# A change to a kernel

A Trainium2 kernel in raw Bass. Each change is traced through the code before it is run; then its result is given, and at the end why.

## The inputs

From the reference program:

~~~python
D_MODEL = 1024
BATCH = 1
SEQ = 256
DEPTH = 1
GRID_W = 64
CTX_LEN = 256
EPS = 1e-6
DN_HEADS = 4
DN_DK = 128
DN_DV = 128
DN_KEY = DN_HEADS * DN_DK
DN_VAL = DN_HEADS * DN_DV
DN_CONV = 3
CHUNK = 64
SC_WIDTH = 512
SC_CONV = 3
FN_GROUPS = 4
FN_GROUP_DIM = 128
FN_WIDTH = FN_GROUPS * FN_GROUP_DIM
N_BRANCH = 3
D_FF = ((8 * D_MODEL // 3 + 255) // 256) * 256
IN_SIZES = (2 * DN_KEY + DN_VAL, DN_VAL, 4 * DN_HEADS, 3 * SC_WIDTH, FN_WIDTH)
N_IN = 2 * DN_KEY + DN_VAL + DN_VAL + 4 * DN_HEADS + 3 * SC_WIDTH + FN_WIDTH
DEPTH_2 = 2
HEAD_DIM = 64
ROPE_BASE = 10000.0
CHUNK_2 = 128
D_RET = D_MODEL // 2
D_MLSTM = D_MODEL // 2
H_RET = D_RET // HEAD_DIM
H_MLSTM = D_MLSTM // HEAD_DIM
CONV_W = 3
AB_IN = 4 * D_RET + 4 * D_MLSTM + 4 * H_MLSTM
AB_SPLITS = tuple(int(s) for s in np.cumsum([D_RET] * 4 + [D_MLSTM] * 4))
H_ATTN = D_MODEL // HEAD_DIM
H_KV = 4
GQA_G = H_ATTN // H_KV
WINDOW = 128
BLK = 128
ATTN_IN = D_MODEL + 2 * H_KV * HEAD_DIM
def setup_inputs(seed=0):
    out = dict(first_inputs(seed))
    for name, value in second_inputs(seed + 1).items():
        if name != "x":
            out[name + "_2"] = value
    return out
def setup_inputs(seed=0):
    import zlib
    import numpy as np
    out = dict(_drawn_inputs(seed))
    spreads = {}
    factors = {'ctx': 12.032,
     'c_ctx': 20.693,
     'norm1_g': 6.198,
     'dn_a_log': 2.978,
     'dn_onorm_g': 35.307,
     'b_gate': 8.0,
     'norm2_g': 8.0,
     'final_g': 2.683,
     'norm_w_2': 5.555,
     'ret_norm_w_2': 8.0,
     'mlstm_conv_b_2': 64.0,
     'mlstm_norm_w_2': 46.26,
     'attn_q_norm_w_2': 21.458,
     'attn_k_norm_w_2': 8.0,
     'attn_sink_2': 8.0}
    for name, (base, spread) in spreads.items():
        noise = np.random.default_rng([zlib.crc32(name.encode()), seed]).standard_normal(out[name].shape)
        drawn = base * np.exp(spread * noise) if base else spread * noise
        out[name] = jnp.asarray(drawn.astype(out[name].dtype))
    for name, factor in factors.items():
        out[name] = (out[name] * factor).astype(out[name].dtype)
    return out
~~~

## The kernel

This version passes the check below. Parts that the changes do not touch are left out, as marked.

~~~python
import numpy as np
import concourse.bass as bass
import concourse.mybir as mybir
F32 = mybir.dt.float32
F32R = mybir.dt.float32r
ALU = mybir.AluOpType
ACT = mybir.ActivationFunctionType
AX = mybir.AxisListType
P = 128
D = 1024
KD = D // P
L = 256
T = 2 * L
# ... lines 14 to 16 left out
FF = ((8 * D // 3 + 255) // 256) * 256
KF = FF // P
BANKS = 8
RAW = 3
# ... lines 21 to 27 stand in the diff
LV = 7
MOD_LEVELS = (1, 3, 5)
SMALL = {}
_n = 0
for _name, _w in (("cvec", 32), ("bmod", 144), ("gain", 48), ("fing", 8), ("bgate", 24), ("dconv", 36),
# ... lines 33 to 35 left out
    SMALL[_name] = (_n, _n + _w)
# ... lines 37 to 44 left out
CALL, NCALL = _columns((("ident", P), ("mean_d", P), ("ones", P), ("mean_128", P), ("mean_64", P), ("big_f", P),
                        ("big_b", P)))
# ... lines 47 to 54 stand in the diff
ALL_POOL = ("z", "scc", "sx", "sb", "fn", "mg", "mv", "mo")
def make_plan():
    tile, chunks, entries, entry_of, fences = {}, [], [], {}, []
    def add(*key):
        tile[key] = len(tile)
    def chunk(name, i):
        chunks.append({"name": name, "i": i, "last": None, "entries": []})
    def direct(keys):
        for key in keys:
            add(*key)
        chunks[-1]["last"] = len(tile) - 1
    def entry(words, keys):
        c = chunks[-1]
# ... lines 68 to 73 left out
        entries.append({"chunk": len(chunks) - 1, "off": off, "words": words, "by": by, "nth": nth})
    def split(name, i, keys, words=KD * P):
        chunk(name, i)
# ... lines 77 to 80 left out
    def load(name, i, keys):
        chunk(name, i)
# ... lines 83 to 88 left out
    def by_token(name, i, keys):
        chunk(name, i)
# ... lines 91 to 97 left out
    mods = [0]
    def mod(count=1):
        for _ in range(count):
            n = mods[0]
            if n < MODS:
                chunk("mod", n)
                direct([("modrow", n)])
# ... lines 105 to 110 stand in the diff
        add("sp", name)
    def ffn(name, early=None):
        for g, (k0, nk) in enumerate(GROUPS):
            if g == 2 and early:
                norm(early)
            for j in range(k0, k0 + nk):
                if j == 0:
                    load("ffn_in" + name, 0, [("fa" + name, 0), ("fb" + name, 0)])
                    mod()
                    spread({"0": "a2", "1": "b2", "2": "c2"}[name])
                    mod(1 if name == "0" else 2)
                    use([("fa" + name, 0), ("fb" + name, 0)])
                else:
# ... lines 124 to 130 stand in the diff
    for _ in range(MODS_FIRST):
        mod()
        if mods[0] == MODS_FIRST - 1:
# ... lines 134 to 140 stand in the diff
        split("w_in", j, [(what, i), (what, i + 1)])
        if j >= 8:
# ... lines 143 to 148 stand in the diff
        if g == 0:
            add("l2s", 7)
# ... lines 151 to 155 left out
    for b, (gate, y) in enumerate((("g1", "ysc"), ("g2", "yfn"))):
        if b:
# ... lines 158 to 163 stand in the diff
    fence()
    for s in range(NC + 1):
        two, past = (2 * s, 2 * s + 1), (2 * s - 2, 2 * s - 1)
        if s < NC:
            for n in two:
# ... lines 169 to 177 stand in the diff
                add("V", n)
            for n in past:
# ... lines 180 to 218 left out
    for j in range(2):
        chunk("w_dn_out", j)
        direct([("ydn", 4 * j + i) for i in range(4)])
# ... lines 222 to 225 left out
    norm("a2")
# ... lines 227 to 362 left out
def build(nc, dram, out):
    tile, chunks, entries, entry_of, fences = make_plan()
# ... lines 365 to 367 left out
    def sb(name, shape, at=None, dt=F32):
        n = int(np.prod(shape[1:]))
        start = words[0] if at is None else at
        assert start + n <= limit, (name, start + n, limit)
        if at is None:
            words[0] += n
        return nc.alloc_sbuf_tensor_at(name, list(shape), dt, offset=base + 4 * start)
    raw = [sb(f"raw{i}", [P, SLOT]) for i in range(RAW)]
# ... lines 376 to 385 left out
    mods = sb("mods", [P, 3, 48, 2])
    coef = sb("coef", [P, 6, KD, 2])
# ... lines 388 to 401 left out
    arena = words[0]
    def S(name):
        a, b = SMALL[name]
        return small[:, a:b]
# ... lines 406 to 420 left out
    a2 = arena + 12288
    cb = sb("cb", [P, 3, 520], a2)
    cy = sb("cy", [P, 2, 520], a2 + 1560)
    vT = sb("vT", [P, 4, T], a2 + 2600)
    scb = sb("scb", [P, 4, L], a2 + 4648)
    scy = sb("scy", [P, 4, L], a2 + 5672)
    fnT = sb("fnT", [P, 4, L], a2 + 4648)
    fch = sb("fch", [P, 2, 4, 2, P], a2)
    fy = sb("fy", [P, 4, L], a2 + 6696)
    sgate = sb("sgate", [P, KD, L], a2 + 2600)
    rows = sb("rows", [P, 4, T], arena + 8192)
# ... lines 432 to 434 left out
    B = {name: sb("d_" + name, [P, 2, 4, CH], a2 + 1024 * i) for i, name in enumerate(DB)}
# ... lines 436 to 440 left out
    Tmc = sb("d_Tmc", [P, 2, 4, 64], a2 + 1024 * DB.index("Tm"))
    TTc = sb("d_TTc", [P, 2, 4, 64], a2 + 1024 * DB.index("Tm") + 512)
    Yc = sb("d_Yc", [P, 2, 4, 64], a2 + 1024 * DB.index("Y"))
# ... lines 444 to 449 stand in the diff
    zsave = sb("zsave", [P, 4, L], h_at - 4096)
# ... lines 451 to 526 left out
    landed = [nc.alloc_semaphore(f"landed{i}") for i in range(RAW)]
# ... lines 528 to 533 left out
    def sem(name):
        if name not in named:
            named[name] = nc.alloc_semaphore(name)
        return named[name]
    def full(eng, *key):
        eng.wait_ge(psum_full, tile[key] + 1)
    def evacuated(eng, *key):
        eng.wait_ge(bank_free[tile[key] % BANKS], tile[key] // BANKS + 1)
    def bank(*key):
        return ps[:, tile[key] % BANKS, :]
    def free(ins, *key):
# ... lines 545 to 550 stand in the diff
        x = entries[e]
        return raw[x["chunk"] % RAW][:, x["off"]:x["off"] + x["words"]]
# ... lines 553 to 562 left out
    def linker(eng, who, s):
        def link(ins):
            own[who] += 1
            ins.then_inc(s, 1)
            eng.wait_ge(s, own[who])
# ... lines 568 to 572 left out
    def softplus_act(act, link, name, r, midway=None):
# ... lines 574 to 581 left out
        V = nc.vector
# ... lines 583 to 593 left out
        V = nc.vector
# ... lines 595 to 603 left out
    HALF = (slice(0, 64), slice(64, P))
    def groups_of(name):
        return {"a2": (2, 3), "b1c": (0, 1), "c2": (2, 3)}.get(name, (0, 1, 2, 3))
# ... lines 607 to 618 left out
    def _(sp):
        sp.dma_start(small[:, 0:NSMALL], dram["small"]).then_inc(sem("small_in"), 16)
        sp.dma_start(call[:], dram["const_all"]).then_inc(sem("small_in"), 16)
        sp.dma_start(res_c[:], dram["ctx"]).then_inc(sem("x_in"), 16)
        sp.dma_start(res_l[:], dram["x"]).then_inc(sem("x_in"), 16)
        for n, ch in enumerate(chunks):
            if n >= RAW:
# ... lines 626 to 633 stand in the diff
                sp.dma_start(c1[:], dram["const_1"]).then_inc(sem("c1_in"), 16)
            if (ch["name"], ch["i"]) == ("ffn_in0", 0):
                full(sp, "ydn", KD - 1)
                sp.dma_start(res_c[:], dram["ctx_2"]).then_inc(sem("ctx2_in"), 16)
                sp.dma_start(c2[:], dram["const_2"]).then_inc(sem("ctx2_in"), 16)
            if (ch["name"], ch["i"]) == ("w_at", 0):
                full(sp, "fo1", 3 * KD - 1)
                sp.dma_start(window[:], dram["window"]).then_inc(sem("window_in"), 16)
        evacuated(sp, "fo2", 3 * KD - 1)
        sp.dma_start(out, res_l[:]).then_inc(sem("stored"), 16)
        sp.wait_ge(sem("stored"), 16)
    @block.gpsimd
    def _(pool):
        link = linker(pool, "pool", pool_own)
# ... lines 648 to 655 left out
        for key in (("g1", 7), ("g2", 7)):
# ... lines 657 to 729 left out
    def _(pe):
# ... lines 731 to 742 left out
        def slot(name, i):
# ... lines 744 to 746 left out
            assert (chunks[n]["name"], chunks[n]["i"]) == (name, i), (chunks[n], name, i)
            chunk_no[0] += 1
            chunk_landed(pe, n)
            return raw[n % RAW]
        def dense(key, xh, xl, nk, cols, before=None):
# ... lines 752 to 784 left out
        def hdense(key, cols, first=None):
            out_cols = ALL if cols == ALL else slice(0, L)
            dense(key, lambda k: h_hi[:, k, cols], lambda k: h_lo[:, k, cols], KD, out_cols,
                  (lambda k: pe.wait_ge(sem(first + "_h"), k + 1)) if first else None)
        modn = [0]
        def mod_one():
# ... lines 791 to 794 left out
            if n < MODS:
                w = slot("mod", n)
# ... lines 797 to 803 stand in the diff
                close(ins)
            if 0 < n <= MODS:
# ... lines 806 to 810 left out
        def mod(count=1):
            for _ in range(count):
                mod_one()
# ... lines 814 to 828 left out
        def spread(name):
            pe.wait_ge(sem(name + "_rc"), 1)
            b = begin("sp", name)
# ... lines 832 to 848 left out
        def group_spread(key, src, heads=1):
            b = begin(*key)
            for g in range(4):
                rows = (slice(0, P),) if heads == 1 else HALF
                for e, h in enumerate(rows):
# ... lines 854 to 888 left out
        def ffn(nm, norm_name, halves, early=None, after=None):
            cols = slice(T - L * halves, T)
            xh, xl = lambda k: h_hi[:, k, cols], lambda k: h_lo[:, k, cols]
            for g, (k0, nk) in enumerate(GROUPS):
                if g == 2 and early:
                    norm(early)
                for j in range(k0, k0 + nk):
                    if j == 0:
                        mod()
                        spread(norm_name)
                        mod(1 if nm == "0" else 2)
                        dense_pair([("fa" + nm, 0), ("fb" + nm, 0)], xh, xl, cols, norm_name)
                    else:
                        for what in ("fa", "fb"):
# ... lines 903 to 909 stand in the diff
                    if g == 2 and after:
# ... lines 911 to 913 left out
        for _ in range(MODS_FIRST):
            mod()
# ... lines 916 to 925 stand in the diff
        for what in ("z", "scc", "sx", "sb", "fn"):
# ... lines 927 to 971 left out
        for br, (gate, y, src) in enumerate((("g1", "ysc", scy), ("g2", "yfn", fy))):
            for m in range(KD):
                hdense((gate, m), LAT)
# ... lines 975 to 1041 left out
        for s in range(NC):
            two = (2 * s, 2 * s + 1)
# ... lines 1044 to 1052 stand in the diff
                b = begin("X0T", n)
                for i in hh:
# ... lines 1055 to 1107 left out
                    ins = nc.tensor.matmul(b[near, 64 * i:64 * i + 64], B["A"][far, d, i, near],
                                           B["TT"][far, d, i, far], start=True, stop=True)
# ... lines 1110 to 1414 left out
    def _(act):
        link = linker(act, "act", act_own)
        A = nc.scalar.activation
        eps = S("eps")
        modn = [0]
        def hi(e):
            x = entries[e]
            if x["off"] == 0:
                chunk_landed(act, x["chunk"])
# ... lines 1424 to 1427 left out
        def mod(count=1):
            for _ in range(count):
                n = modn[0]
                modn[0] += 1
# ... lines 1432 to 1437 stand in the diff
            ins.then_inc(sem(name + "_sq"), 1)
# ... lines 1439 to 1451 left out
        def shift(name, nidx, nm_res):
            lay, sec = nidx // 2, 3 * (nidx % 2)
            for k in range(KD):
                act.wait_ge(sem(name + "_mul"), k + 1)
                for r, cc in nm_res:
                    v = 0 if r is res_l else 1
                    ins = A(h_hi[:, k, cc], hraw[:, k % 4, cc], ACT.Identity,
                            bias=mods[:, lay, 8 * sec + k, v:v + 1])
                ins.then_inc(sem(name + "_hi"), 1)
        def decay(d, n):
            if d + n == 0:
                act.wait_ge(sem("ctx2_in"), 32)
            if n < 8:
                A((Wd if d == 0 else Wb)[:, 4 * (n % 2) + n // 2, :], K2("dist_f" if d == 0 else "dist_b"), ACT.Exp,
                  scale=S("lgb")[:, 8 * d + n:8 * d + n + 1])
            else:
                A(QD[:, d, n - 8, :], K2("pos_f" if d == 0 else "pos_b"), ACT.Exp,
                  scale=S("lgp")[:, 2 * (n - 8) + d:2 * (n - 8) + d + 1])
        CT, LT = (res_c, slice(0, L)), (res_l, slice(L, T))
        def final_squares(k):
            A(sqh[:, k, L:T], res_l[:, k, :], ACT.Square)
            A(sqh[:, k, 0:L], res_l[:, k, :], ACT.Square, scale=S("fing")[:, k:k + 1]).then_inc(sem("b1_sq"), 1)
        def ffn(nm, halves, early=None, after=None):
            c0 = T - L * halves
            for g, (k0, nk) in enumerate(GROUPS):
# ... lines 1477 to 1480 left out
                for j in range(k0, k0 + nk + 1):
                    if g == 2 and early and j == k0 + 1:
                        full(act, "sp", early)
                        free(A(rstdc[:], bank("sp", early)[:, 0:L], ACT.Copy), "sp", early)
                    if j < k0 + nk:
                        ahead("fa" + nm, j)
                        full(act, "fa" + nm, j)
                        if j >= 4:
# ... lines 1489 to 1495 stand in the diff
                        A(gh[:, i - k0, c0:T], sil[:, i % 4, c0:T], ACT.Copy).then_inc(sem("g_hi" + nm), 1)
                for m in range(KD):
                    ahead("fo" + nm, KD * g + m, depth=min(SPLIT, KD * (3 - g) + 2 - m))
                    if nm == "0" and g < 2 and m < 6:
                        decay(g, 2 * m)
                        decay(g, 2 * m + 1)
                    if g == 2 and after == "c1":
                        behind(after, m, lambda k: ("fo" + nm, 2 * KD + k), (CT, LT))
# ... lines 1504 to 1509 left out
        A(S("cvec"), S("cvec"), ACT.Silu).then_inc(sem("cst_ready"), 1)
# ... lines 1511 to 1517 left out
        for m in range(13):
# ... lines 1519 to 1529 left out
            if m >= 1:
# ... lines 1531 to 1533 left out
                if not 4 <= i < 8:
                    A(dst[:, 0:L], cy[:, i % 2, 0:L], ACT.Silu)
# ... lines 1536 to 1542 stand in the diff
        A(rows[0:64, 0, :], bank("ba", 0)[0:64, :], ACT.Identity, bias=S("dtb")[0:64, :]).then_inc(sem("dsp_x"), 1)
        A(RM[64:P, :], bank("ba", 0)[64:P, :], ACT.Sigmoid)
        ahead("z", 0)
        free(A(tiny[:, 0:1], S("alog"), ACT.Exp), "ba", 0)
        softplus_act(act, link, "dsp", rows[0:64, :, :], lambda: ahead("z", 1))
        m = 0
        for what in ("z", "scc", "sx", "sb", "fn"):
            for i in range(4):
# ... lines 1551 to 1557 left out
                    A(sqr[:, m % 2, cc], qk[:, m, cc], ACT.Square).then_inc(sem("l2_sq"), 1)
                ahead(what, i)
# ... lines 1560 to 1565 stand in the diff
                elif what == "fn":
                    full(act, "fn", i)
# ... lines 1568 to 1575 left out
        ahead("g1", 0)
# ... lines 1577 to 1597 left out
        for gate, off, dst in (("g1", 8, gate0), ("g2", 16, sgate)):
            for m in range(8):
                ahead(gate, m)
                full(act, gate, m)
                free(A(dst[:, m, :], bank(gate, m)[:, 0:L], ACT.Sigmoid, bias=S("bgate")[:, off + m:off + m + 1]),
                     gate, m)
        def open_gate(m, how=ACT.Sigmoid):
            full(act, "g0", m)
            free(A(ogate[:, m, :], bank("g0", m)[:, 0:L], how, bias=S("bgate")[:, m:m + 1]), "g0", m)
        def decay_exp(s, d):
# ... lines 1608 to 1610 left out
            A(E2[s % 2][:, d], E2[s % 2][:, d], ACT.Exp, scale=-1.0).then_inc(sem("D"), 1)
# ... lines 1612 to 1618 left out
        for s in range(NC):
# ... lines 1620 to 1628 left out
                A(eGl(s, d), GRb[:, d, :, end], ACT.Exp).then_inc(sem("eGl"), 1)
            for d in range(2):
# ... lines 1631 to 1639 stand in the diff
                for d in range(2):
                    n = 2 * s + d
# ... lines 1642 to 1680 left out
        for k in range(KD):
            evacuated(act, "ydn", k)
            A(mgh[:, k, :], merged[:, k, :], ACT.Copy).then_inc(sem("mg_hi"), 1)
        mod(2)
        for m in range(KD):
            ahead("wo", m, depth=min(SPLIT, KD + 2 - m))
            behind("a2", m, lambda k: ("wo", k), (LT,))
        root("a2")
# ... lines 1689 to 1698 left out
        A(rfin[:], bank("sp", "b1")[:, L:T], ACT.Copy).then_inc(sem("fin_copied"), 1)
# ... lines 1700 to 1745 left out
        def conv_silu(m):
            dst = lq[:, m, :] if m < 4 else lk[:, m - 4, :]
            act.wait_ge(sem("mconv_sum"), m + 1)
            A(dst.rearrange("p (r w) -> p r w", r=2),
              cy2[:, m % 2, 0:2 * (L + 1)].rearrange("p (r w) -> p r w", r=2)[:, :, 0:L], ACT.Silu,
              bias=S("mcb")[:, m:m + 1]).then_inc(sem("mconv_done"), 1)
# ... lines 1752 to 1771 left out
        A(scr[0:64, 0, :], scr[0:64, 1, :], ACT.Identity, bias=S("gatef")[0:64, :]).then_inc(sem("mlf_x"), 1)
# ... lines 1773 to 1905 left out
    def _(dve):
        link = linker(dve, "dve", dve_own)
        V = nc.vector
# ... lines 1909 to 1916 left out
        def mod(count=1):
            for _ in range(count):
                n = modn[0]
                modn[0] += 1
# ... lines 1921 to 1927 stand in the diff
                    link(V.tensor_reduce(mods[:, lay, 2 * c:2 * c + 2, :], parts, AX.X, ALU.add))
                    free(V.tensor_tensor(mods[:, lay, 2 * c:2 * c + 2, :], mods[:, lay, 2 * c:2 * c + 2, :], bias,
                                         ALU.add), "modcol", n)
                    if c in (7, 19):
                        evacuated(dve, "modcol", n)
                        i = 2 * lay + (c == 19)
                        sec = 1 if c == 7 else 4
# ... lines 1935 to 1940 stand in the diff
            V.reciprocal(rc[rows_n, :], rc[rows_n, :]).then_inc(sem(name + "_rc"), 1)
        def norm(name, idx, halves):
            lay, sec = idx // 2, 3 * (idx % 2)
            full(dve, "sp", name)
            if name == "b1":
                dve.wait_ge(sem("fin_copied"), 1)
            for k in range(KD + 1):
                if k < KD:
                    if k >= 4:
                        dve.wait_ge(sem(name + "_h"), k - 3)
                    for r, cc in halves:
                        v = 0 if r is res_l else 1
                        by = cfin[:, k:k + 1] if (name, v) == ("b1", 0) else coef[:, idx, k, v:v + 1]
                        root_inv = bank("sp", name)[:, cc]
                        if name == "b1":
                            root_inv = bank("sp", name)[:, 0:L] if v == 0 else rstdc[:]
# ... lines 1957 to 1959 left out
                    if k == KD - 1:
                        free(V.memset(rdone[:], 0.0), "sp", name)
                if k > 0:
                    i = k - 1
                    dve.wait_ge(sem(name + "_hi"), i + 1)
                    for r, cc in halves:
                        v = 0 if r is res_l else 1
                        ins = V.scalar_tensor_tensor(h_lo[:, i, cc], hraw[:, i % 4, cc],
                                                     mods[:, lay, 8 * sec + i, v:v + 1],
# ... lines 1969 to 1971 left out
        def ffn(nm, lay, halves, early=None):
            c0 = T - L * len(halves)
            for g, (k0, nk) in enumerate(GROUPS):
# ... lines 1975 to 1977 left out
                for j in range(k0, k0 + nk + 1):
                    if j == 0:
                        mod(2 if nm == "0" else 3)
# ... lines 1981 to 1996 stand in the diff
                    if g:
                        evacuated(dve, "fo" + nm, KD * (g - 1) + m)
                    for i, (r, cc) in enumerate(halves):
                        v = 0 if r is res_l else 1
                        ins = V.scalar_tensor_tensor(r[:, m, :], bank("fo" + nm, KD * g + m)[:, cc],
                                                     mods[:, lay, 40 + m, v:v + 1], r[:, m, :], ALU.mult, ALU.add)
                    free(ins, "fo" + nm, KD * g + m)
# ... lines 2004 to 2014 left out
        for m in range(12):
            ahead("qkv", m)
            evacuated(dve, "qkv", m)
            if m >= 2:
# ... lines 2019 to 2025 stand in the diff
        r = rows[0:64, :, :]
# ... lines 2027 to 2031 left out
        scan_dve(dve, rows[0:64, 0, :], RM[0:64, :], ALU.add, 0.0, "RM_ready")
# ... lines 2033 to 2054 left out
        for i in range(4):
# ... lines 2056 to 2063 left out
            link(conv(cy[:, i % 2, :], row, S("sconv")[:, 3 * i:3 * i + 3], 259))
# ... lines 2065 to 2071 left out
            free(V.tensor_tensor(scy[:, i, :], bank("sb", i)[:, 0:L], scy[:, i, :], ALU.mult), "sb", i)
            if i % 2:
                l2norm(4 + i // 2)
        for i in range(4):
            ahead("fn", i)
            if i % 2:
# ... lines 2078 to 2095 stand in the diff
            link(V.tensor_tensor(sgate[:, m, :], bank("yfn", m)[:, 0:L], sgate[:, m, :], ALU.mult))
            free(V.tensor_tensor(merged[:, m, :], merged[:, m, :], sgate[:, m, :], ALU.add), "yfn", m)
# ... lines 2098 to 2123 left out
        for s in range(NC):
# ... lines 2125 to 2138 left out
            for d in range(2):
                n, c = 2 * s + d, cs[d]
                dve.wait_ge(sem("D"), n + 1)
# ... lines 2142 to 2144 left out
                    ins = V.scalar_tensor_tensor(B["A"][:, d, i], bank("KK", n)[:, P * i:P * i + P], be,
                                                 E[:, d, i], ALU.mult, ALU.mult)
# ... lines 2147 to 2150 left out
                    ins = V.tensor_tensor(Xc[h, d, 0], B["A"][h, d, :, h], mask, ALU.mult)
                ins.then_inc(sem("x0_ready"), 1)
                for h in HALF:
                    ins = V.tensor_copy(Ac[h, d], B["A"][h, d, :, h])
                ins.then_inc(sem("blocks"), 1)
# ... lines 2156 to 2163 stand in the diff
                idb = K1("id64").unsqueeze(1).to_broadcast([P, 4, 64])
                free(V.tensor_tensor(TTc[:, d], idb, bank("X0T", n)[:, 0:256].rearrange("p (h e) -> p h e", h=4),
# ... lines 2166 to 2176 left out
            def beside(lv, d):
# ... lines 2178 to 2188 left out
                if lv == 4:
                    dve.wait_ge(sem("D"), n + 1)
# ... lines 2191 to 2234 left out
        for i in range(2):
            full(dve, "osp", i)
            o = oacc[:, 2 * i:2 * i + 2, :]
            free(V.scalar_tensor_tensor(o, o, S("onorm"), bank("osp", i).rearrange("p (h t) -> p h t", h=2),
# ... lines 2239 to 2244 left out
        for m in range(KD):
            full(dve, "ydn", m)
            evacuated(dve, "g0", max(m, 4))
            link(V.tensor_tensor(ogate[:, m, :], bank("ydn", m)[:, 0:L], ogate[:, m, :], ALU.mult))
            free(V.tensor_tensor(merged[:, m, :], merged[:, m, :], ogate[:, m, :], ALU.add), "ydn", m)
            dve.wait_ge(sem("mg_hi"), m + 1)
# ... lines 2251 to 2256 stand in the diff
            free(V.scalar_tensor_tensor(res_l[:, m, :], bank("wo", m)[:, 0:L], mods[:, 0, 16 + m, 0:1],
                                        res_l[:, m, :], ALU.mult, ALU.add), "wo", m)
        inverse("a2")
        norm("a2", 1, (LT,))
        for d in range(2):
            ins = V.tensor_scalar(tin2[:, 16 + 8 * d:24 + 8 * d], S("lgb")[:, 8 * d:8 * d + 8],
                                  S("poscol")[:, d:d + 1], None, ALU.mult)
        ins.then_inc(sem("kdec_log"), 1)
        ffn("0", 0, (LT,), "b1c")
        link(V.tensor_tensor(cfin, coef[:, 2, :, 0], S("fing"), ALU.mult))
# ... lines 2267 to 2270 left out
        evacuated(dve, "sp", "b1c")
# ... lines 2272 to 2277 left out
        for k in range(KD):
            ahead(("rq", "rk")[k // 4], k % 4)
            V.scalar_tensor_tensor(res_l[:, k, :], res_l[:, k, :], S("fing")[:, k:k + 1], rfin[:],
# ... lines 2281 to 2311 left out
        for s in range(NC):
# ... lines 2313 to 2316 left out
            for what, d in jobs:
# ... lines 2318 to 2321 left out
                first = (s == 0) or (s == 2) or (s == 1 and d == 0)
# ... lines 2323 to 2520 left out
        V.tensor_scalar(nqnw, S("qnw"), -1.0, None, ALU.mult).then_inc(sem("neg_ready"), 1)
# ... lines 2522 to 2541 left out
        for u in range(16 + 2):
# ... lines 2543 to 2570 left out
            if 2 <= u <= 17:
                w_ = u - 2
                full(dve, "ao", w_)
                evacuated(dve, "rs", w_)
                if w_ >= 2:
# ... lines 2576 to 2581 stand in the diff
        ffn("2", 2, (LT,))
    block_cm.__exit__(None, None, None)
def _feat(a):
    return a.reshape(-1, P).T
def _chunks(w, cols=512):
    k, n = w.shape
    return np.ascontiguousarray(w.reshape(k // P, P, n // cols, cols).transpose(2, 1, 0, 3)).reshape(
        n // cols, P, k // P * cols)
def _tiles(w):
# ... lines 2591 to 2596 stand in the diff
    i = np.arange(P)
# ... lines 2598 to 2605 left out
    put(ca, CALL, "mean_d", 1.0 / D)
# ... lines 2607 to 2617 left out
    put(c1, C1, "lev_f", np.concatenate([np.tile(m[0:64, 0:64], (2, 1)) for m in lev], 1))
    put(c1, C1, "lev_b", np.concatenate([np.tile(m[0:64, 0:64].T, (2, 1)) for m in lev], 1))
    put(c1, C1, "id64", np.tile(np.eye(64), (2, 1)))
    ang = 2 * np.pi * (i[:, None] * i[None, :] % P) / P
    put(c1, C1, "dft_ch", np.concatenate([np.cos(ang), np.sin(ang)], 1))
# ... lines 2623 to 2626 left out
    put(c1, C1, "dft_tok", np.concatenate([ct[0:P], st[0:P], ct[P:], st[P:]], 1))
# ... lines 2628 to 2631 left out
    angles = np.concatenate([(tok // GRID)[:, None].astype(f) * inv, (tok % GRID)[:, None].astype(f) * inv], 1)
    put(c2, C2, "rope_c", np.cos(angles).T[i % 32])
    put(c2, C2, "rope_s", np.sin(angles).T[i % 32])
    first = i % 64 < 32
    put(c2, C2, "swap", np.where(first[None, :] & (i[:, None] == i[None, :] + 32), -1.0, 0.0)
        + np.where(~first[None, :] & (i[:, None] == i[None, :] - 32), 1.0, 0.0))
# ... lines 2638 to 2645 left out
    put(c2, C2, "pos_f", np.broadcast_to(i + 1.0, (P, P)))
# ... lines 2647 to 2657 left out
def layout(a):
    f = np.float32
    sm = np.zeros((P, NSMALL), f)
    def put(name, value, rows=slice(None)):
# ... lines 2662 to 2675 left out
    put("dconv", a["dn_conv_w"][0].reshape(3, 12, P)[:, keys_first].transpose(2, 1, 0).reshape(P, 36))
    put("sconv", a["sc_conv_w"][0].reshape(3, 4, P).transpose(2, 1, 0).reshape(P, 12))
# ... lines 2678 to 2683 left out
    put("lgp", a["ret_log_gamma_2"][0].reshape(2, 4, 2, 1).repeat(64, 3).transpose(2, 3, 1, 0).reshape(P, 8))
    put("lgb", np.broadcast_to(a["ret_log_gamma_2"][0].reshape(1, 16), (P, 16)))
    put("mconv", a["mlstm_conv_w_2"][0].reshape(3, 8, P).transpose(2, 1, 0).reshape(P, 24))
# ... lines 2687 to 2693 left out
    put("qnw", np.concatenate([a["attn_q_norm_w_2"][0]] * 2)[:, None])
    put("knw", np.concatenate([a["attn_k_norm_w_2"][0]] * 2)[:, None])
    heads = [8 * (i // 4) + 4 * e + i % 4 for i in range(8) for e in range(2)]
    put("sink", np.broadcast_to(a["attn_sink_2"][0][heads], (P, 16)))
# ... lines 2698 to 2704 left out
    put("poscol", np.stack([P - 1.0 - np.arange(P), np.arange(P) * 1.0], 1))
    ca, c1, c2, window = _constants()
    ab = a["ab_w_in_2"][0]
    mg = np.zeros((D, P), f)
# ... lines 2709 to 2711 left out
    q_cols = at[:, 0:D].reshape(D, 16, 64)[:, heads].reshape(D, D)
    o_rows = a["attn_w_out_2"][0].reshape(16, 64, D)[heads].reshape(D, D)
    w_in = a["w_in"][0]
    ba = np.zeros((D, P), f)
    ba[:, 64:72] = w_in[:, 2048:2056]
    ba[:, 0:4] = w_in[:, 2056:2060]
    ba[:, 32:36] = w_in[:, 2060:2064]
    o = 2064
    w_in_cols = np.concatenate([w_in[:, 512:1024], w_in[:, 0:512], w_in[:, 1024:2048], w_in[:, o + 512:o + 1024], w_in[:, o + 1024:o + 1536],
                                w_in[:, o:o + 512], w_in[:, o + 1536:o + 2048]], 1)
    wg = a["w_gate"][0]
# ... lines 2723 to 2732 stand in the diff
        "w_dn_out": _chunks(a["w_dn_out"][0], 512),
        "w_o": _tiles(a["w_o"][0]),
        "w_ab": _tiles(np.concatenate([ab[:, 0:1024], ab[:, 1536:3072], ab[:, 3584:4096]], 1)),
        "w_abv": np.concatenate([_chunks(ab[:, 1024:1536], 256), _chunks(ab[:, 3072:3584], 256)]),
        "w_abo": _tiles(a["ab_w_out_2"][0]),
        "w_at": _tiles(np.concatenate([q_cols, at[:, D:D + 256]], 1)), "w_atv": _chunks(at[:, D + 256:], 256),
        "w_ato": _tiles(o_rows),
    }
    for nm, w1, w2 in (("0", a["w_ffn_in"][0], a["w_ffn_out"][0]), ("1", a["ffn_w_in_2"][0], a["ffn_w_out_2"][0]),
                       ("2", a["ffn_w_in_2"][1], a["ffn_w_out_2"][1])):
        arrays["ffn_in" + nm] = ffn_in(w1)
        for g, (k0, nk) in enumerate(GROUPS):
            arrays["ffn_out%s_%d" % (nm, g)] = _tiles(w2[P * k0:P * (k0 + nk)])
    return arrays
def kernel(**inputs):
# ... lines 2748 to 2750 left out
    arrays, dram = {}, {}
    for name, a in layout({k: np.asarray(v) for k, v in inputs.items()}).items():
        a = np.ascontiguousarray(a)
        arrays["in_" + name] = a
        dram[name] = nc.dram_tensor("in_" + name, a.shape, mybir.dt.from_np(a.dtype), kind="ExternalInput").ap()
    out = nc.dram_tensor("out_y", [P, KD, L], F32, kind="ExternalOutput").ap()
    build(nc, dram, out)
    r = run_bass_kernel_spmd(nc, [arrays], core_ids=[0])
    y = r.results[0]["out_y"]
    return np.ascontiguousarray(y.transpose(1, 0, 2)).reshape(D, L).T.reshape(1, L, D)
~~~

## The check

Each version is built for the chip and then run in the instruction-level simulator with its race detector on. The run must end, and the outputs must be finite and agree with the reference within bounds. A version can fail by a data race, a semaphore race, a deadlock, NaN or inf, wrong values, a read of memory that it has not written, or a refusal by the build. The simulator fills memory that was never written with NaN and refuses most reads of bytes that still belong to an earlier tile.

## Change 1, to the kernel above

~~~diff
--- before.py
+++ after.py
@@ -21,7 +21,10 @@
 SLOT = KD * 256
 SPLIT = 3
 GROUPS = ((0, 8), (8, 8), (16, 6))
-MODS = 3 * 24
+MOD_IDS = tuple(range(10)) + tuple(range(24, 56))
+MODS = len(MOD_IDS)
+ROW_IDS = tuple(range(10, 24)) + tuple(range(56, 72))
+ROWS_G, ROWS_0 = 10, 14
 MODS_FIRST = 9
 EPS = 1e-6
 BIG = 1e30
@@ -47,8 +50,8 @@
 C1, NC1 = _columns((("lev_f", (LV - 1) * 64), ("lev_b", (LV - 1) * 64), ("id64", 64), ("dft_ch", 2 * P), ("dft_tok", 4 * L)))
 C2, NC2 = _columns((("rope_c", L), ("rope_s", L), ("swap", P), ("dist_f", P), ("dist_b", P),
                     ("keep_f", P), ("keep_b", P), ("pos_f", P), ("pos_b", P), ("pair", 4 * P), ("pairx", 4 * P), ("hot", 40)))
-def sprinkled(nm, j):
-    return {"1": (4, 10, 18), "2": (2,)}.get(nm, ()).count(j)
+def row_chunk(nm, j):
+    return {"0": {1: 10, 3: 11, 5: 12, 7: 13}, "1": {j: 13 + j for j in range(1, 17)}}.get(nm, {}).get(j)
 RETENTION_NORM = ((), (("rss", 0),), (("rss", 1), ("rsp", 0), ("rss", 2)), (("rsp", 1), ("rss", 3), ("rsp", 2)))
 MLSTM_NORM = ((("mss", 0), ("mss", 1), ("msp", 0)),
               (("mss", 2), ("msp", 1), ("mss", 3), ("msp", 2), ("msp", 3)))
@@ -105,6 +108,9 @@
             if 0 < n <= MODS:
                 add("modcol", n - 1)
             mods[0] += 1
+    def rows_mod(i):
+        chunk("rmod", i)
+        chunks[-1]["rows"] = i
     def norm(name):
         add("ss", name)
     def spread(name):
@@ -124,7 +130,8 @@
                     split("ffn_in" + name, j, [("fa" + name, j), ("fb" + name, j)])
                 if g == 2 and early and j == k0:
                     spread(early)
-                mod(sprinkled(name, j))
+                if row_chunk(name, j) is not None:
+                    rows_mod(row_chunk(name, j))
             for mp in range(KD // 2):
                 split("ffn_out%s_%d" % (name, g), mp, [("fo" + name, KD * g + 2 * mp + i) for i in range(2)], nk * P)
     norm("a1")
@@ -134,7 +141,8 @@
             spread("a1")
     for j in range(6):
         split("w_in", j, [("qkv", 2 * j), ("qkv", 2 * j + 1)])
-        mod()
+        if j == 2:
+            mod()
     split("w_ba", 0, [("ba", 0)])
     for j in range(6, 16):
         what, i = (("z", 0), ("scc", 0), ("sx", 0), ("sb", 0), ("fn", 0))[(j - 6) // 2][0], 2 * (j % 2)
@@ -143,6 +151,8 @@
             add("l2", j - 8)
         if j >= 9:
             add("l2s", j - 9)
+    rows_mod(0)
+    rows_mod(1)
     add("gt", 0)
     for g in range(4):
         add("fch", g)
@@ -158,6 +168,7 @@
             fence()
         for j in range(4):
             split("w_gate", 4 * b + j, [(gate, 2 * j), (gate, 2 * j + 1)])
+            rows_mod(2 + 4 * b + j)
         for j in range(2):
             chunk("w_scfn", 2 * b + j)
             direct([(y, 4 * j + i) for i in range(4)])
@@ -169,9 +180,7 @@
                 add("GR", n)
             for n in two:
                 add("KK", n)
-        if s == 0:
-            mod(4)
-        else:
+        if s > 0:
             for n in past:
                 add("W", n)
             for n in past:
@@ -444,6 +453,7 @@
     Ac = sb("d_Ac", [P, 2, 4, 64], a2 + 1024 * DB.index("Y") + 512)
     eGl = lambda s, d: tiny[:, (160, 184)[s % 2] + 4 * d:(164, 188)[s % 2] + 4 * d]
     oacc = sb("oacc", [P, 4, L], a2 + 7168)
+    cond = (sb("cond0", [P, D], a2 + 8192), sb("cond1", [P, D], arena + 15360), sb("cond2", [P, D], arena + 15360))
     GRb = sb("GRb", [P, 2, 4, CH], arena + 9216)
     St = sb("St", [P, 2, 4, P], a2 + 8192)
     ogate = sqh[:, :, 0:L]
@@ -545,6 +555,9 @@
         ins.then_inc(bank_free[tile[key] % BANKS], 1)
     def chunk_landed(eng, n):
         eng.wait_ge(landed[n % RAW], 16 * (n // RAW + 1))
+    rmod_at = [n for n, ch in enumerate(chunks) if ch["name"] == "rmod"]
+    def summed(eng, i):
+        eng.wait_ge(sem("row_sums"), 2 * i + 2)
     def entry_split(eng, e):
         eng.wait_ge(lo_ready[entries[e]["by"]], entries[e]["nth"])
     def part(e):
@@ -626,8 +639,18 @@
                 old = chunks[n - RAW]
                 if old["last"] is not None:
                     sp.wait_ge(psum_full, old["last"] + 1)
+                if old["name"] == "rmod":
+                    summed(sp, old["i"])
                 for e in old["entries"]:
                     entry_split(sp, e)
+            if (ch["name"], ch["i"]) == ("w_in", 8):
+                sp.dma_start(cond[0][:], dram["cond"][0]).then_inc(sem("cond_in"), 16)
+            if (ch["name"], ch["i"]) == ("rmod", ROWS_G):
+                full(sp, "ydn", KD - 1)
+                sp.dma_start(cond[1][:], dram["cond"][0]).then_inc(sem("cond_in"), 16)
+            if (ch["name"], ch["i"]) == ("rmod", ROWS_0):
+                full(sp, "abo", KD - 1)
+                sp.dma_start(cond[2][:], dram["cond"][1]).then_inc(sem("cond_in"), 16)
             src = dram[ch["name"]][ch["i"]]
             sp.dma_start(raw[n % RAW][:, 0:src.shape[1]], src).then_inc(landed[n % RAW], 16)
             if n == MODS_FIRST + 4:
@@ -797,7 +820,7 @@
                 b = begin("modrow", n)
                 for k in range(KD):
                     j = k % 4
-                    o = SMALL["cvec"][0] + 16 * min(n // 24, 1) + 2 * k
+                    o = SMALL["cvec"][0] + 16 * min(MOD_IDS[n] // 24, 1) + 2 * k
                     ins = nc.tensor.matmul(b[32 * j:32 * j + 32, 0:256], small[:, o:o + 32],
                                            w[:, 256 * k:256 * k + 256], start=(k < 4), stop=(k >= 4),
                                            skip_group_check=True)
@@ -903,7 +926,6 @@
                             dense((what + nm, j), xh, xl, KD, cols)
                     if g == 2 and early and j == k0:
                         spread(early)
-                    mod(sprinkled(nm, j))
                 for m in range(KD):
                     dense(("fo" + nm, KD * g + m), lambda k: gh[:, k, cols], lambda k: gl[:, k, cols], nk, cols,
                           (lambda k: pe.wait_ge(sem("g_split" + nm), k0 + k + 1)) if m == 0 else None)
@@ -916,10 +938,9 @@
             if modn[0] == MODS_FIRST - 1:
                 spread("a1")
         hdense_pair([("qkv", 0), ("qkv", 1)], "a1")
-        mod()
         for m in range(2, 12):
             hdense(("qkv", m), LAT if 4 <= m < 8 else ALL)
-            if m % 2:
+            if m == 5:
                 mod()
         hdense(("ba", 0), ALL)
         m = 0
@@ -1044,9 +1065,7 @@
             lat = s >= 2
             cs = chunk_of(s)
             before_blocks(s)
-            if s == 0:
-                mod(4)
-            else:
+            if s > 0:
                 new_values(s - 1)
             for n in two:
                 pe.wait_ge(sem("x0_ready"), n + 1)
@@ -1432,6 +1451,9 @@
                 if n < MODS:
                     full(act, "modrow", n)
                     free(A(modrow[:, n % 2, :], bank("modrow", n)[:, 0:256], ACT.Copy), "modrow", n)
+        def condition(i):
+            act.wait_ge(sem("cond_in"), 16 * (i + 1))
+            A(cond[i][:], cond[i][:], ACT.Silu).then_inc(sem("cond_ready"), 1)
         def square(name, k, nm_res, dst=sqh):
             for r, cc in nm_res:
                 ins = A(dst[:, k, cc], r[:, k, :], ACT.Square)
@@ -1489,7 +1511,8 @@
                             act.wait_ge(sem("g_split" + nm), j - 3)
                         free(A(sil[:, j % 4, c0:T], bank("fa" + nm, j)[:, c0:T], ACT.Silu), "fa" + nm, j)
                         ahead("fb" + nm, j)
-                        mod(sprinkled(nm, j))
+                        if j == 0 and nm in "01":
+                            condition(1 + int(nm))
                     if j > k0:
                         i = j - 1
                         evacuated(act, "fb" + nm, i)
@@ -1536,7 +1559,7 @@
                 A(dst[:, L:T].rearrange("p (r w) -> p r w", r=4),
                   cy[:, i % 2, L + 1:L + 1 + 4 * (GRID + 1)].rearrange("p (r w) -> p r w", r=4)[:, :, 0:GRID],
                   ACT.Silu).then_inc(sem("conv_done"), 1)
-            if m < 12 and m % 2:
+            if m == 5:
                 mod()
         ahead("ba", 0)
         full(act, "ba", 0)
@@ -1560,6 +1583,8 @@
                 if what == "z":
                     full(act, "z", i)
                     free(A(zsave[:, i, :], bank("z", i)[:, 0:L], ACT.Silu), "z", i)
+                    if i == 3:
+                        condition(0)
                 elif what == "scc":
                     full(act, "scc", i)
                     free(A(scb[:, i, :], bank("scc", i)[:, 0:L], ACT.Copy), "scc", i)
@@ -1631,9 +1656,7 @@
                 decay_exp(s, d)
                 if s > 0:
                     weights_out(2 * s - 2 + d)
-            if s == 0:
-                mod(4)
-            else:
+            if s > 0:
                 for d in range(2):
                     values_out(2 * s - 2 + d)
             for lv in range(1, LV):
@@ -1921,7 +1944,7 @@
                 if 0 < n <= MODS:
                     n -= 1
                     full(dve, "modcol", n)
-                    lay, c = n // 24, n % 24
+                    lay, c = MOD_IDS[n] // 24, MOD_IDS[n] % 24
                     o = 48 * lay + 2 * c
                     bias = S("bmod")[:, o:o + 2].unsqueeze(2).to_broadcast([P, 2, 2])
                     parts = bank("modcol", n)[:, 0:256].rearrange("p (m j r) -> p m r j", m=2, j=4)[:, :, 0:2, :]
@@ -1935,6 +1958,22 @@
                         g = S("gain")[:, 8 * i:8 * i + 8].unsqueeze(2).to_broadcast([P, KD, 2])
                         link(V.scalar_tensor_tensor(coef[:, i], mods[:, lay, 8 * sec:8 * sec + 8, :], 1.0, g,
                                                     ALU.add, ALU.mult))
+        def row_sums(i):
+            lay, c = ROW_IDS[i] // 24, ROW_IDS[i] % 24
+            which = 2 if i >= ROWS_0 else int(i >= ROWS_G)
+            n = rmod_at[i]
+            dve.wait_ge(sem("cond_ready"), which + 1)
+            chunk_landed(dve, n)
+            for e in range(2):
+                w = raw[n % RAW][:, D * e:D * e + D]
+                o = 2 * c + e
+                V.tensor_tensor_reduce(w, w, cond[which][:], 1.0, S("bmod")[:, 48 * lay + o:48 * lay + o + 1],
+                                       ALU.mult, ALU.add, mods[:, lay, o, 0:1]).then_inc(sem("row_sums"), 1)
+            if c == 19:
+                summed(dve, i)
+                k = 2 * lay + 1
+                link(V.scalar_tensor_tensor(coef[:, k, :, 0], mods[:, lay, 32:40, 0], 1.0,
+                                            S("gain")[:, 8 * k:8 * k + 8], ALU.add, ALU.mult))
         def inverse(name):
             rows_n = group_rows(name)
             evacuated(dve, "ss", name)
@@ -1981,16 +2020,19 @@
                     if j < k0 + nk:
                         ahead("fa" + nm, j)
                         ahead("fb" + nm, j)
+                        if row_chunk(nm, j) is not None:
+                            row_sums(row_chunk(nm, j))
                         evacuated(dve, "fa" + nm, j)
                         full(dve, "fb" + nm, j)
                         free(V.tensor_tensor(sil[:, j % 4, c0:T], bank("fb" + nm, j)[:, c0:T], sil[:, j % 4, c0:T],
                                              ALU.mult), "fb" + nm, j)
-                        mod(sprinkled(nm, j))
                     if j > k0:
                         i = j - 1
                         dve.wait_ge(sem("g_hi" + nm), i + 1)
                         V.tensor_tensor(gl[:, i - k0, c0:T], sil[:, i % 4, c0:T],
                                         gh[:, i - k0, c0:T].bitcast(F32), ALU.subtract).then_inc(sem("g_split" + nm), 1)
+                if nm == "0":
+                    summed(dve, ROWS_0 - 1)
                 for m in range(KD):
                     ahead("fo" + nm, KD * g + m, depth=min(SPLIT, KD * (3 - g) + 2 - m))
                     full(dve, "fo" + nm, KD * g + m)
@@ -2019,7 +2061,7 @@
                 dve.wait_ge(sem("conv_done"), m - 1)
             at, n = (L + 1, 259) if 4 <= m < 8 else (0, 516)
             conv(cy[:, m % 2, at:], cb[:, m % 3, at:], S("dconv")[:, 3 * m:3 * m + 3], n).then_inc(sem("conv_sum"), 1)
-            if m % 2:
+            if m == 5:
                 mod()
         ahead("ba", 0)
         dve.wait_ge(sem("dsp_x"), 1)
@@ -2078,18 +2120,22 @@
                 l2norm(6 + i // 2)
         l2norm(8)
         ahead("g1", 0)
+        row_sums(0)
+        row_sums(1)
         dve.wait_ge(sem("eG"), 1)
         link(V.tensor_tensor(tiny[:, 96:128].rearrange("p (c x) -> p c x", c=NC),
                              tiny[:, 64:96].rearrange("p (c x) -> p c x", c=NC), GT[:, :, 64:72], ALU.mult))
-        def gates(gate):
+        def gates(gate, first):
             for m in range(KD):
                 ahead(gate, m)
-        gates("g1")
+                if m % 2:
+                    row_sums(first + m // 2)
+        gates("g1", 2)
         for m in range(KD):
             evacuated(dve, "g1", m)
             full(dve, "ysc", m)
             free(V.tensor_tensor(merged[:, m, :], bank("ysc", m)[:, 0:L], gate0[:, m, :], ALU.mult), "ysc", m)
-        gates("g2")
+        gates("g2", 6)
         for m in range(KD):
             evacuated(dve, "g2", m)
             full(dve, "yfn", m)
@@ -2156,8 +2202,6 @@
                 dve.wait_ge(sem("x0_ready"), n + 1)
                 idb = K1("id64").unsqueeze(1).to_broadcast([P, 4, 64])
                 V.tensor_tensor(Tmc[:, d], idb, Xc[:, d, 0], ALU.subtract).then_inc(sem("t_init"), 1)
-            if s == 0:
-                mod(4)
             for d in range(2):
                 n = 2 * s + d
                 full(dve, "X0T", n)
@@ -2251,6 +2295,7 @@
             V.tensor_tensor(mgl[:, m, :], merged[:, m, :], mgh[:, m, :].bitcast(F32),
                             ALU.subtract).then_inc(sem("mg_split"), 1)
         mod(2)
+        summed(dve, ROWS_G - 1)
         for m in range(KD):
             ahead("wo", m, depth=min(SPLIT, KD + 2 - m))
             full(dve, "wo", m)
@@ -2576,6 +2621,7 @@
                     dve.wait_ge(sem("ao_lo"), w_ - 1)
                 free(V.tensor_tensor(otmp[:, w_ % 2, :], bank("ao", w_)[:, 0:P], rinv[:, w_ % 2, :], ALU.mult),
                      "ao", w_)
+        summed(dve, len(ROW_IDS) - 1)
         project("ato", 2, (LT,))
         inverse("c2")
         norm("c2", 5, (LT,))
@@ -2591,6 +2637,9 @@
     k, n = w.shape
     return np.ascontiguousarray(w.reshape(k // P, P, n // 256, 2, P).transpose(2, 1, 3, 0, 4)).reshape(
         n // 256, P, 2 * k)
+def _rows(w):
+    k, n = w.shape
+    return np.ascontiguousarray(w.T.reshape(n // 256, 2, P, k).transpose(0, 2, 1, 3)).reshape(n // 256, P, 2 * k)
 def _tokens(x):
     return np.ascontiguousarray(x.T.reshape(KD, P, -1).transpose(1, 0, 2))
 def _constants():
@@ -2723,10 +2772,13 @@
     order = [wg[:, D:2 * D], wg[:, 2 * D:3 * D], wg[:, 0:D]]
     def ffn_in(w):
         return _tiles(w.reshape(D, 2, KF, P).transpose(0, 2, 1, 3).reshape(D, 2 * FF))
+    w_mod = (a["w_mod"][0], a["ada_w_2"][0], a["ada_w_2"][1])
     arrays = {
         "small": sm, "const_all": ca, "const_1": c1, "const_2": c2, "window": window,
         "x": _tokens(a["x"][0]), "ctx": _tokens(a["ctx"][0]), "ctx_2": _tokens(a["ctx_2"][0]),
-        "mod": np.concatenate([_chunks(w, 256) for w in (a["w_mod"][0], a["ada_w_2"][0], a["ada_w_2"][1])]),
+        "mod": np.concatenate([_chunks(w, 256) for w in w_mod])[list(MOD_IDS)],
+        "rmod": np.concatenate([_rows(w) for w in w_mod])[list(ROW_IDS)],
+        "cond": np.stack([np.broadcast_to(a[k][0], (P, D)) for k in ("c", "c_2")]),
         "w_in": _tiles(w_in_cols), "w_ba": _chunks(ba, P), "w_mg": _chunks(mg, P),
         "w_scfn": np.concatenate([_chunks(a["w_sc_out"][0], 512), _chunks(a["w_fn_out"][0], 512)]),
         "w_gate": _tiles(np.concatenate(order, 1)),
~~~

### Trace

1. Hunks in order.
- `MOD_IDS` keeps 42 matmul chunks; `ROW_IDS` names 30 chunks for DVE. `row_chunk` replaces `sprinkled`.
- Plan: `rows_mod` adds "rmod" chunks with no PSUM tile; `mod()` calls leave w_in, the s == 0 step and the FFNs.
- Buffers: `cond0` at a2+8192, `cond1` and `cond2` at arena+15360, 1024 words each.
- `rmod_at`, `summed` on semaphore `row_sums`.
- SP: slot release for rmod, three `cond_in` DMAs.
- PE: condition index through `MOD_IDS`, `mod` calls removed.
- ACT: `condition(i)`, `mod` at m == 5 only, s == 0 mods removed.
- DVE: `MOD_IDS` decoding, `row_sums`, its calls, `summed` waits, removed mods.
- Host: `_rows`, arrays "mod", "rmod", "cond".

2. Index coverage. `ROW_IDS` is 10..23 and 56..71, so 14 + 16 = 30. Calls: `row_sums(0)`, `(1)`, `gates("g1", 2)` gives 2..5, `gates("g2", 6)` gives 6..9, ffn "0" at j = 1, 3, 5, 7 gives 10..13, ffn "1" at j = 1..16 gives 14..29. Plan order is the same: 0, 1, then `2 + 4 * b + j`, then the FFN ones. Every index comes once and in order, so `2 * i + 2` matches the two increments per call.

3. Values. `_rows` gives, for chunk c, partition p and half e, column 256c + 128e + p with 1024 contiguous k. `w = raw[...][:, D * e:D * e + D]` and `o = 2 * c + e` select that column. The seed is bmod at 48*lay + o, the bias formerly added. `cond` rows are c for layer 0 and c_2 for layer 2, put through SiLU. A slot holds 2048 words, exactly the chunk's width.

4. Row results fill only v = 0. Does any consumer need v = 1? Layer 0 chunks 10..23 are m 20..47: `wo` reads `mods[:, 0, 16 + m, 0:1]`, `norm("a2", 1, (LT,))` and `ffn("0", 0, (LT,), ...)` are latent only. Layer 2 chunks 8..23 serve `project("ato", 2, (LT,))`, `norm("c2", 5, (LT,))` and `ffn("2", 2, (LT,))`. Norm c1, which also treats CT, reads layer 2 chunks 0..7, ids 48..55, kept on the matmul path. Coefficients: c == 19 is row 9 (coef 1) and row 25 (coef 5), each behind `summed(dve, i)`. No consumer of v = 1 was lost.

5. The `mod` order. All four streams put the tenth call after qkv 5: the plan at j == 2 and PE, ACT and DVE at m == 5. The s == 0 `mod(4)` disappears from all four. By the tenth call column 8 is done; column 9 (m 18, 19) is written in DVE's eleventh call, before `wo`. Is its final add visible to `wo` m = 2? The call after it runs `link(V.tensor_reduce(...))`, which waits on a later DVE instruction; the Trainium skill makes the VectorE queue strict FIFO, so that wait stands behind the add.
- Layer 1 arrives earlier than before, since call 11 already takes id 24 where the old code took id 10.

6. DVE reads of new rows. `summed(dve, ROWS_G - 1)` precedes `wo`; `summed(dve, ROWS_0 - 1)` follows the j loop of ffn "0" and precedes `40 + m`; `summed(dve, len(ROW_IDS) - 1)` precedes ato. ACT's `shift` bias follows `_mul` from DVE. The VectorE page warns that same-engine read-after-write needs a semaphore; these waits supply it.

7. Raw slots. DMA to a slot waits `summed(sp, old["i"])`; both in-place reductions have ended at 2i + 2. DVE waits `chunk_landed(dve, n)` before reading. The output over w stays inside its own slot and each half is private. All operands are fp32 SBUF, legal for VectorE. The builder lines for `tensor_tensor_reduce` are not printed, and the argument list is self-consistent.

8. `cond_in` counts. Waits are 16, 32, 48. DMA 1 follows `full(sp, "ydn", 7)`, far beyond `condition(0)`; DMA 2 follows abo 7. One transfer is in flight at a time, so 16(i+1) has one meaning. ACT's wait in z 3 needs SP to reach w_in 8, already needed by nearby splits; the wait in ffn "0" j = 0 needs rmod 10, whose slot belonged three chunks back to a mod chunk consumed by PE. No cycle there.

9. Overlaps. `cond0` covers a2+8192..9216, the range of `St`; its last read is `row_sums(9)` at g2 m = 7, before DVE starts its s loop. The first writer of `St` is in left-out lines. `cond1` at a2+3072 is written after ydn 7, when the delta-net tiles there are spent; FFN buffer addresses are left out.

10. Ring order with RAW = 3. Chunks: w_in 15, r0, r1, wg0, r2, wg1. wg1 reuses r1's slot, and r2 reuses r0's. Could DVE block in `ahead("g1", 0)` before `row_sums(0)`? With three entries from the key, that call reaches g1 2, in wg1. It blocks only if DVE, not the pool, splits g1 2; the lines setting "by" and the body of `ahead` are left out. Pool also walks `("g1", 7)`, so it splits a share. This stays open.

11. Other ring places. At FFN j, `ahead` reaches fb j+1; that chunk reuses R(j-1), summed one trip earlier. At g1 m = 2, wg2 reuses r2, summed at m = 1. At g1 6 and 7, wg4 reuses r5, summed only after m = 7; the plan's `fence()` in that neighbourhood presumably bounds `ahead`, though its use is left out. Middle and last trips agree.

12. Weighing. Values, indices, counts and slot releases close on printed lines. The riskiest new access is the in-place reduction in a raw slot, closed by `summed(sp, old["i"])`. The leading residual danger is a hang at the gate lookahead, then an ordering fault on `cond0` against `St`; neither follows from printed lines. The forecast is a pass, with moderate confidence.

Verdict before the run: it passes the check (chance of passing: 60 in 100).

### Result

The version passed the check. It also gave the right result on a Trainium2 chip.

## Why change 1 passed

A near version deadlocked:

~~~text
DeadlockException: Deadlock detected!
simulate(): machine quiescent with 18 timeline(s) still parked — deadlock:
  core 0 I-10397: parked on SemWait { wait: SyncWait { sync_type: semaphore, id: 113, ant_name: Some("lo_dve"), wait_mode: sem_ge_imm, wait_value: Some(83), wait_reg: None }, receive_overhead_ns: 12 }
  core 0 I-1223: parked on SemWait { wait: SyncWait { sync_type: semaphore, id: 112, ant_name: Some("hi_ready"), wait_mode: sem_ge_imm, wait_value: Some(196), wait_reg: None }, receive_overhead_ns: 35 }
[cut]
~~~

From that version to this one:

~~~diff
--- before.py
+++ after.py
@@ -2032,5 +2032,6 @@
                         V.tensor_tensor(gl[:, i - k0, c0:T], sil[:, i % 4, c0:T],
                                         gh[:, i - k0, c0:T].bitcast(F32), ALU.subtract).then_inc(sem("g_split" + nm), 1)
-                summed(dve, {"0": ROWS_0, "1": len(ROW_IDS), "2": len(ROW_IDS)}[nm] - 1)
+                if nm == "0":
+                    summed(dve, ROWS_0 - 1)
                 for m in range(KD):
                     ahead("fo" + nm, KD * g + m, depth=min(SPLIT, KD * (3 - g) + 2 - m))
@@ -2621,4 +2622,5 @@
                 free(V.tensor_tensor(otmp[:, w_ % 2, :], bank("ao", w_)[:, 0:P], rinv[:, w_ % 2, :], ALU.mult),
                      "ao", w_)
+        summed(dve, len(ROW_IDS) - 1)
         project("ato", 2, (LT,))
         inverse("c2")
~~~

The easiest place to break was the position of `summed`, which waits for `row_sums >= 2 * i + 2`. Only DVE raises `row_sums`, so a wait that DVE meets before it has issued the matching `row_sums(i)` calls can never end. That rule follows from the code plus the VectorE queue's strict FIFO order in the Trainium skill.

In the near version the wait stood after every group's `j` loop. `GROUPS` splits `j` into 0..7, 8..15 and 16..21. For ffn "1", `row_chunk` gives rows 14..29 at `j` = 1..16. After group 0 DVE has issued rows 0..20, which is 42 increments, but waited for `len(ROW_IDS) - 1` = 29, which needs 60. Rows 21..29 stood behind that wait. The message shows waiters on `lo_dve` and `hi_ready`, and it is cut. The part shown does not name `row_sums`, so these are likely waiters downstream of the stopped DVE.

This version keeps the in-loop wait only for `nm == "0"`. Its rows 10..13 come at `j` = 1, 3, 5, 7, all in group 0, so 28 increments meet the wait for 28. `summed(dve, len(ROW_IDS) - 1)` now stands before `project("ato", 2, (LT,))`, after row 29 was issued at `j` = 16 and before `project` and the later layer 2 steps read these rows. The coefficients made earlier, in `row_sums(25)`, have their own `summed(dve, i)`.

The trace in hindsight. Step 6 placed the three waits rightly, but never counted the increments DVE has issued at each; step 2's list of calls supplies what that count needs. So the deciding hazard was covered only in part.

Step 1 is false where "`mod()` calls leave w_in, the s == 0 step and the FFNs": one call stays in w_in at `j == 2`, and each FFN keeps its calls at `j == 0`. Step 5 itself uses the one that stays in w_in.

Step 11 is too wide where it says that the chunk of fb j+1 "reuses R(j-1)": that holds only inside a group of ffn "1". In ffn "0" the rows come at odd `j` alone, and counting three chunks back shows that no "ffn_in0" chunk takes an rmod slot.

Steps 10 and 11 rested on the left-out body of `ahead`, and step 11 on a guess about `fence()`; step 9 left the first writer of `St` open. The run shows no hang at the gate lookahead and no reported race on `cond0`. The chip's right result agrees.

To carry over. When a wait for one fixed count of an engine's own counter stands after every group's loop, count the increments that engine has issued by the end of the first group, not by the end of all groups.
